# A change to a kernel

A Trainium2 kernel in Tile. Each change is traced through the code before it is run; then its result is given, and at the end why.

## The inputs

From the reference program:

~~~python
D_MODEL = 2048
BATCH = 1
SEQ = 512
DEPTH = 1
N_META = 16
SB_HEADS = 8
SB_HEAD_DIM = D_MODEL // 16
SB_WIDTH = SB_HEADS * SB_HEAD_DIM
POOL_WINDOWS = (2, 4, 8, 16)
POOL_GROUPS = len(POOL_WINDOWS)
POOL_WIDTH = D_MODEL // 2
POOL_GROUP_DIM = POOL_WIDTH // POOL_GROUPS
Q_BLOCK = 128
RMS_EPS = 1e-6
IN_SIZES = (SB_WIDTH, SB_WIDTH, SB_WIDTH, SB_WIDTH, POOL_WIDTH, POOL_WIDTH, D_MODEL, D_MODEL)
IN_COLS = sum(IN_SIZES)
DEPTH_2 = 2
MIX_WIDTH = D_MODEL
EPS = 1e-6
BLOCK = 128
NEG = -1e30
SWA_WIDTH = MIX_WIDTH // 2
SWA_HEAD_DIM = 64
SWA_Q_HEADS = SWA_WIDTH // SWA_HEAD_DIM
SWA_KV_HEADS = 2
SWA_GROUP = SWA_Q_HEADS // SWA_KV_HEADS
WINDOW = 128
MLA_WIDTH = MIX_WIDTH - SWA_WIDTH
MLA_V_DIM = 128
MLA_HEADS = MLA_WIDTH // MLA_V_DIM
MLA_NOPE_DIM = 128
MLA_ROPE_DIM = 64
MLA_QK_DIM = MLA_NOPE_DIM + MLA_ROPE_DIM
Q_LORA_RANK = 384
KV_LORA_RANK = 256
ROPE_THETA = 10000.0
A_Q = SWA_Q_HEADS * SWA_HEAD_DIM
A_KV = SWA_KV_HEADS * SWA_HEAD_DIM
A_GATE = SWA_WIDTH
def setup_inputs(seed=0):
    out = dict(first_inputs(seed))
    for name, value in second_inputs(seed + 1).items():
        if name != "x":
            out[name + "_2"] = value
    return out
def setup_inputs(seed=0):
    import zlib
    import numpy as np
    out = dict(_drawn_inputs(seed))
    spreads = {}
    factors = {'meta_tokens': 2.995,
     'norm_gain': 5.166,
     'attn_norm_g_2': 7.321,
     'swa_sinks_2': 29.784,
     'q_a_norm_g_2': 8.0,
     'kv_a_norm_g_2': 8.0,
     'final_norm_g_2': 8.096}
    for name, (base, spread) in spreads.items():
        noise = np.random.default_rng([zlib.crc32(name.encode()), seed]).standard_normal(out[name].shape)
        drawn = base * np.exp(spread * noise) if base else spread * noise
        out[name] = __import__('jax').numpy.asarray(drawn.astype(out[name].dtype))
    for name, factor in factors.items():
        out[name] = (out[name] * factor).astype(out[name].dtype)
    return out
~~~

## The kernel

This version passes the check below. Parts that the changes do not touch are left out, as marked.

~~~python
import numpy as np
import concourse.bass as bass
import concourse.tile as tile
from concourse import mybir
F32 = mybir.dt.float32
F32R = mybir.dt.float32r
AF = mybir.ActivationFunctionType
ALU = mybir.AluOpType
AX = mybir.AxisListType
PSUM = bass.MemoryType.PSUM
DRAM = bass.MemoryType.DRAM
P = 128
D = 2048
KT = D // P
S = 512
META = 16
NT = S + META
EPS = 1e-6
CH = 1024
STAGE_BUFS = 5
H_BUFS = 3
L_BUFS = 3
AHEAD = 2
U_BUFS = 79
HALF = META + S // 2
UW = 2 * HALF
EVEN_ODD = [*range(0, KT, 2), *range(1, KT, 2)]
SIDE_BANKS = 4
STEP = 2500
C_ID, C_MASK, C_TRI, C_END = 0, 128, 256, 384
L_COS, L_SIN, L_D, L_END = 0, 512, 1024, 1536
V_NG, V_FG, V_G0, V_G1, V_FG2, V_PS, V_QA, V_KV, V_SK, V_END = 0, 16, 32, 48, 64, 80, 88, 94, 98, 130
ZC0 = [0, 112, 240, 368, 496]
ZW = [512, 400, 272, 144, 16]
ZN = [128, 128, 128, 128, 16]
def mmcost(n):
    return max(108.0, 216.0 * n / 512)
class Unit:
    def __init__(self, chunks, body):
        self.chunks = chunks
        self.body = body
class Job:
    def __init__(self, load=None, src=None, frees=(), half=False):
        self.load, self.src, self.frees, self.half = load, src or self, frees, half
        self.after = self.later = ()
        self.tile = None
        self.w = load.shape[-1] if load is not None else src.w
class Flush:
    def __init__(self, unit):
        self.unit = unit
class Group:
    def __init__(self, blocks, X, evacs, cols, meta=0):
        self.b, self.X, self.evacs, self.cols, self.meta = blocks, X, evacs, cols, meta
class K:
    def __init__(self, nc, tc, ins, out):
        self.nc, self.tc, self.i, self.out = nc, tc, ins, out
        self.clock = 0.0
        self.gens = []
        self.side_live = 0
        self.hold = None
        self.held = []
    def U(self, name, dt=F32):
        return self.up.tile([P, UW], dt, tag="u", name=name)
    def UR(self, name):
        return self.U(name, F32R)
    def small(self, name):
        return self.smp.tile([P, 4], F32, tag="sm", name=name)
    def bank(self, name):
        return self.pp.tile([P, 512], F32, tag="b", name=name)
    def side_bank(self, name):
        self.side_live += 1
        return self.bank(name)
    def done(self, n=1):
        self.side_live -= n
    def start(self, gen, ready=0.0):
        g = [gen, self.clock + ready, 0, False]
        self.gens.append(g)
        return g
    def advance(self, g):
        try:
            cost, delay, need = next(g[0])
            self.clock += cost
            g[1] = self.clock + delay
            g[2] = need
        except StopIteration:
            g[3] = True
            self.gens.remove(g)
    def poll(self):
        for g in list(self.gens):
            if g[1] <= self.clock and self.side_live + g[2] <= SIDE_BANKS:
                self.advance(g)
        if self.held and self.hold[3]:
            self.release()
    def need(self, *gs):
        for g in gs:
            while not g[3]:
                if self.side_live + g[2] > SIDE_BANKS:
                    others = [x for x in self.gens if x is not g]
                    self.advance(others[0])
                else:
                    self.advance(g)
    def run(self, plan):
        plan = self.expand(plan)
# ... lines 104 to 122 left out
    def fetch(self, n):
        while self.di < min(n, len(self.jobs)):
            j = self.jobs[self.di]
            if j.load is not None:
                if self.raw >= STAGE_BUFS:
                    break
                self.raw += 1
                t = j.tile = self.wp.tile([P, CH], F32, tag="ws", bufs=STAGE_BUFS, name="ws")
                cuts = [0, 256, j.w] if self.di == 0 else [0, j.w]
                for a, b in zip(cuts, cuts[1:]):
                    self.nc.sync.dma_start(t[:, a:b], j.load[:, a:b])
            self.di += 1
    def ahead(self, n):
        n = min(n, len(self.jobs))
        while self.si < n:
# ... lines 138 to 142 left out
            h = self.wp.tile([P, CH], F32R, tag="wh", bufs=H_BUFS, name="wh")
# ... lines 144 to 149 left out
            else:
                l = self.wp.tile([P, CH], F32R, tag="wl", bufs=L_BUFS, name="wl")
# ... lines 152 to 161 left out
            for x, y in late:
                self.nc.gpsimd.dma_start(x.tile[:, :w], y, accum_op=ALU.add)
            self.si += 1
    def chunk(self):
        self.ahead(self.ci + 1 + AHEAD)
        self.fetch(self.si + STAGE_BUFS)
        w = self.split_w.pop(self.ci)
        self.ci += 1
        return w
# ... lines 171 to 199 left out
        q5.after = ((p1, p6),)
# ... lines 201 to 204 left out
            def body():
                wh, wl = self.chunk()
                if first:
                    st[region] = self.bank("g" + region)
                o = st[region][:, c0 - lom:c1 - lom] if c0 < mid else st[region][:, lo - lom:mid - lom]
                mm = nc.tensor.matmul
                nj = len(g.X)
                for part in range(2):
                    for n in range(nj):
                        xh, xl, oh, ol = g.X[n][op]
                        xh, xl = xh[:, oh + c0:oh + c1], xl[:, ol + c0:ol + c1]
                        sl = slice(n * P, n * P + P)
                        if part == 0:
                            mm(o, wh[:, sl], xh, start=first and n == 0, stop=False, skip_group_check=True)
                            mm(o, wh[:, sl], xl, start=False, stop=False, skip_group_check=True)
                        else:
                            mm(o, wl[:, sl], xh, start=False, stop=n == nj - 1, skip_group_check=True)
                        if n % 4 == 3 or part == 0 and n % 2:
                            yield 4 * 118
                after(st[region])
# ... lines 225 to 228 left out
        def after1(a):
            st["y0"], st["y1"] = self.U("y0"), self.U("y1")
            nc.scalar.copy(st["y0"][:, two], a[:, main])
            if g.meta:
                nc.scalar.copy(st["y0"][:, hi:hi + g.meta], a[:, :g.meta])
        def after2(a):
            nc.scalar.copy(st["y0"][:, one], a[:, wide])
        def after5(c):
            nc.vector.tensor_tensor(st["y1"][:, two], c[:, main], st["y0"][:, two], ALU.subtract)
        def after6(b):
            y = st["y1"]
            nc.vector.tensor_tensor(y[:, lo:mid], b[:, main], st["y0"][:, two], ALU.add)
            if g.meta:
                nc.vector.tensor_tensor(y[:, lom:lo], b[:, :g.meta], st["y0"][:, hi:hi + g.meta], ALU.add)
        def after3(c):
            v = st["y1"][:, one]
            nc.vector.tensor_tensor(v, c[:, wide], v, ALU.subtract)
        def after7(b):
            w = st["y1"][:, two]
            nc.vector.tensor_tensor(w, w, b[:, main], ALU.subtract)
            g.evacs[1](st["y1"])
        def after4(b):
            nc.vector.tensor_tensor(st["y0"][:, two], b[:, main], st["y0"][:, two], ALU.add)
            g.evacs[0](st["y0"])
# ... lines 253 to 256 left out
    def mm3(self, out, a, b, start, stop, skip=False):
        (ah, al), (bh, bl) = a, b
        mm = self.nc.tensor.matmul
        mm(out, ah, bh, start=start, stop=False, skip_group_check=skip)
        mm(out, ah, bl, start=False, stop=False, skip_group_check=skip)
        mm(out, al, bh, start=False, stop=stop, skip_group_check=skip)
    def low(self, l, src, h, eng=None):
        (eng or self.nc.vector).tensor_tensor(l, src, h.bitcast(F32), ALU.subtract)
    def split(self, h, l, src, eng=None):
        self.nc.scalar.copy(h, src)
        self.low(l, src, h, eng)
# ... lines 268 to 291 left out
    def evacuate(self, f, b):
        if self.hold is not None and not self.hold[3]:
            self.held.append((f, b))
            if sum(len(x) if isinstance(x, list) else 1 for _, x in self.held) >= 6:
                self.release()
        else:
            f(b)
    def release(self):
        self.need(self.hold)
        self.hold = None
        for f, b in self.held:
            f(b)
        self.held.clear()
# ... lines 305 to 308 left out
        def body():
            if pre:
                pre()
            if ntok <= 512:
                b = self.bank("pm")
                outs = [(b[:, :ntok], lo, lo + ntok)]
            else:
                h = ntok // 2
                b = [self.bank("pm"), self.bank("pm2")]
                outs = [(b[0][:, :h], lo, lo + h), (b[1][:, :h], lo + h, lo + ntok)]
            for c in range(len(chunks)):
                w = self.chunk()
                yield from self.gemm(w, kts[c * 8:c * 8 + 8], rhs, outs, c == 0, c == len(chunks) - 1)
            self.evacuate(evac, b)
        return Unit(chunks, body)
    def pair_unit(self, srcs, rhs, evacs, lo=0, kts=list(range(KT))):
        chunks = [s[:, c * CH:c * CH + CH] for c in range(2) for s in srcs]
        def body():
            bs = [self.bank("pm") for _ in srcs]
            for c in range(2):
                for n, b in enumerate(bs):
                    w = self.chunk()
                    yield from self.gemm(w, kts[c * 8:c * 8 + 8], rhs, [(b[:, :S], lo, lo + S)], c == 0, c == 1)
                    if c == 1:
                        self.evacuate(evacs[n], b)
        return Unit(chunks, body)
    def rsqrt(self, ms, out, n, cost=0):
        nc = self.nc
        y = self.U("rsy")
        t = self.U("rst")
        nc.scalar.activation(y[:, :n], ms[:, :n], AF.Ln)
        nc.scalar.activation(y[:, :n], y[:, :n], AF.Exp, scale=-0.5)
        yield cost, 2500, 0
        nc.vector.tensor_tensor(t[:, :n], y[:, :n], y[:, :n], ALU.mult)
        nc.vector.scalar_tensor_tensor(t[:, :n], t[:, :n], -0.5, ms[:, :n], ALU.mult, ALU.mult)
        nc.vector.scalar_tensor_tensor(out[:, :n], t[:, :n], 1.5, y[:, :n], ALU.add, ALU.mult)
    def colsum(self, accs, n, name, ones=None):
        accs = accs if isinstance(accs, list) else [accs]
        pcs = [(0, n)] if n <= 512 else [(0, n // 2), (n // 2, n)]
        r = []
        for a, b in pcs:
            ps = self.side_bank(name)
            for x, acc in enumerate(accs):
                self.nc.tensor.matmul(ps[:, :b - a], self.ones if ones is None else ones, acc[:, a:b], start=x == 0, stop=x == len(accs) - 1)
            r.append((ps, a, b))
        return r
# ... lines 355 to 367 left out
    def halves(self, acc, n):
        h, l = self.UR("ach"), self.UR("acl")
        self.split(h[:, :n], l[:, :n], acc[:, :n])
        return [h, l]
    def addto(self, acc, src, n, first):
        if first:
            self.nc.gpsimd.tensor_copy(acc[:, :n], src[:, :n])
        else:
            self.nc.gpsimd.tensor_tensor(acc[:, :n], acc[:, :n], src[:, :n], ALU.add)
    def sigmoid_of(self, p, n=S):
        nc = self.nc
        e = self.U("sg")
        nc.vector.tensor_scalar(e[:, :n], p, -80.0, None, ALU.max)
        nc.scalar.activation(e[:, :n], e[:, :n], AF.Exp, scale=-1.0)
        nc.scalar.activation(e[:, :n], e[:, :n], AF.Ln, bias=1.0)
        nc.scalar.activation(e[:, :n], e[:, :n], AF.Exp, scale=-1.0)
        return e
    def build(self):
        nc, tc, i = self.nc, self.tc, self.i
        with tc.tile_pool(name="cst", bufs=1) as cp, tc.tile_pool(name="wp", bufs=1, reuse_waits="tile") as self.wp, \
                tc.tile_pool(name="up", bufs=U_BUFS, reuse_waits="tile") as self.up, \
                tc.tile_pool(name="smp", bufs=16, reuse_waits="tile") as self.smp, \
                tc.tile_pool(name="pp", bufs=8, space=PSUM, reuse_waits="tile") as self.pp, \
                tc.tile_pool(name="dp", bufs=1, space=DRAM) as self.dp, tc.manual_schedule():
            nc.scalar.preload_act_table_set("natural_log_exp_and_others")
            self.vec = cp.tile([P, V_END], F32, name="vec")
            self.cst = cp.tile([P, C_TRI], F32, name="cst")
            self.ident = self.cst[:, C_ID:C_ID + P]
            self.maskneg = self.cst[:, C_MASK:C_MASK + P]
            self.ones = cp.tile([P, P], F32, name="ones")
            nc.vector.memset(self.ones, 1.0)
            self.trir = cp.tile([P, 2 * P], F32R, name="trir")
            self.rsb = cp.tile([P, NT], F32, name="rsb")
            self.v4 = [cp.tile([16, 2, P], F32R, name=f"v4_{n}") for n in range(2)]
            self.xs = [self.dp.tile([KT, P, S], F32, name=f"xs{n}") for n in range(2)]
            self.smd = self.dp.tile([2 * KT, P, S], F32, name="smd")
            self.oad = [self.dp.tile([8, P, S], F32, name=f"oad{n}") for n in range(2)]
            self.opd = [self.dp.tile([8, P, S], F32, name=f"opd{n}") for n in range(2)]
# ... lines 406 to 410 left out
    def vcol(self, base, n):
        return self.vec[:, base + n:base + n + 1]
    def block1(self, plan):
# ... lines 414 to 416 left out
        def load():
            acc = [self.U("acc0"), self.U("acc1")]
            xts = {}
            for n, kt in enumerate(EVEN_ODD):
                if n in (1, 8, 12):
                    self.fetch((1, 8, 12).index(n) + 1)
                xt = xts[kt] = self.U("xt")
                nc.sync.dma_start(xt[:, :NT], i["xT"][kt])
                if n == 0:
                    nc.sync.dma_start(self.vec, i["vec"])
            done = []
            def scale_x():
                kt = EVEN_ODD[len(done)]
                done.append(kt)
                xt = xts[kt]
                h, l = self.UR("xh"), self.UR("xl")
                g = self.vcol(V_NG, kt)
                nc.scalar.activation(h[:, :NT], xt[:, :NT], AF.Copy, scale=g)
                nc.vector.scalar_tensor_tensor(l[:, :NT], xt[:, :NT], g, h[:, :NT].bitcast(F32), ALU.mult, ALU.subtract)
                self.X[kt] = (h, l)
# ... lines 437 to 441 left out
            def sums():
                tri = self.U("tri")
                nc.sync.dma_start(self.cst, i["cst"][:, :C_TRI])
                nc.sync.dma_start(tri[:, :P], i["cst"][:, C_TRI:])
                for kt in range(KT):
                    sq = self.U("sq")
                    nc.scalar.activation(sq[:, :NT], xts[kt][:, :NT], AF.Square)
                    a, e = acc[kt % 2], (nc.gpsimd, nc.vector)[kt % 2]
                    if kt < 2:
                        e.tensor_copy(a[:, :NT], sq[:, :NT])
# ... lines 452 to 460 left out
        def build(xts):
            for j in range(KT // 2):
# ... lines 463 to 467 left out
                nc.vector.tensor_tensor(a[:, HALF:NT], x0[:, HALF:NT], x1[:, HALF:NT], ALU.subtract)
                nc.gpsimd.tensor_tensor(b[:, HALF:NT], x0[:, META:HALF], x0[:, HALF:NT], ALU.subtract)
                nc.vector.tensor_scalar(a[:, :META], x0[:, :META], -1.0, None, ALU.mult)
                nc.vector.tensor_tensor(a[:, META:HALF], a[:, HALF:NT], x0[:, META:HALF], ALU.subtract)
                nc.vector.tensor_tensor(b[:, :HALF], x1[:, :HALF], a[:, :HALF], ALU.add)
                yield 0, 900, 0
                h, l = self.UR("sh"), self.UR("sl")
                self.split(h[:, :NT], l[:, :NT], a[:, :NT])
                s4 = self.UR("s4")
                self.split(s4[:, :HALF], s4[:, HALF:], b[:, :HALF])
                b3.append(b)
                X0, X1 = self.X[2 * j], self.X[2 * j + 1]
# ... lines 480 to 483 left out
        def build3():
            self.need(st["build"])
            for j, b in enumerate(b3):
                h, l = self.X[2 * j]
                c = slice(HALF, NT)
                self.split(h[:, c], l[:, c], b[:, c])
            self.X.clear()
        X = self.X
        XS = self.XS = []
        b3 = []
        hd = [dict() for _ in range(8)]
        self.oa, self.op = [None] * 8, [None] * 8
        def wt(n):
            return i["w_in"][n]
        def rs_mult(y, c=1.0, lo=META):
            nc.vector.scalar_tensor_tensor(y[:, lo:NT], y[:, lo:NT], c, self.rsb[:, lo:NT], ALU.mult, ALU.mult)
        def gate_gen(y, done):
            yield 0, 0, 0
            e, p = self.U("sg"), y[:, META:NT]
            nc.vector.tensor_scalar(e[:, :S], p, -80.0, None, ALU.max)
            yield 0, 1500, 0
# ... lines 505 to 507 left out
            yield 0, 500, 0
            nc.scalar.activation(e[:, :S], e[:, :S], AF.Exp, scale=-1.0)
            yield 0, 1500, 0
            nc.gpsimd.tensor_tensor(e[:, :S], p, e[:, :S], ALU.mult)
            done(e)
        def ev_gate(d, key):
            def f(y):
                rs_mult(y)
                d["g", key] = self.start(gate_gen(y, lambda e: d.__setitem__(key, e)), 1500)
            return f
        def split_gen(y, lo, done, eng=None):
            yield 0, 0, 0
            h, l = self.UR("eh"), self.UR("el")
            nc.scalar.copy(h[:, :NT - lo], y[:, lo:NT])
            yield 0, 1000, 0
            self.low(l[:, :NT - lo], y[:, lo:NT], h[:, :NT - lo], eng)
            done((h, l))
        def ev_q(d):
            def f(y):
                rs_mult(y, P ** -0.5)
                d["gq"] = self.start(split_gen(y, META, lambda r: d.__setitem__("q", r)), 1500)
            return f
        def ev_k(d):
            def f(y):
                rs_mult(y, 1.0, 0)
                def done(r):
                    d["k"] = r
                    self.need(d["gq"])
                    d["gen"] = self.start(self.stick(d))
                self.start(split_gen(y, 0, done, nc.gpsimd), 1500)
            return f
        def ev_v(d):
            def f(y):
                rs_mult(y, 1.0, 0)
                d["v"] = y
            return f
        def group(n0, n1, evacs, meta=0):
            blocks = [i["w_in"][n][:, c:c + CH] for n in (n0, n1) for c in (0, CH)]
            return Group(blocks, XS, evacs, (META, HALF, NT), meta)
        def sig(n, p):
            self.start(sig_gen(n, p), 1500)
        def sig_gen(n, p):
            yield 0, 0, 0
            e = self.U("sg")
            nc.vector.tensor_scalar(e[:, :S], p, -80.0, None, ALU.max)
            yield 0, 1500, 0
            nc.scalar.activation(e[:, :S], e[:, :S], AF.Exp, scale=-1.0)
            yield 0, 500, 0
            nc.scalar.activation(e[:, :S], e[:, :S], AF.Ln, bias=1.0)
            yield 0, 500, 0
            nc.scalar.activation(e[:, :S], e[:, :S], AF.Exp, scale=-1.0)
            nc.sync.dma_start(self.smd[n], e[:, :S])
        def ev_m(n):
            def f(b):
                p = self.U("p")
                nc.vector.tensor_tensor(p[:, :S], b, self.rsb[:, META:NT], ALU.mult)
                sig(n, p[:, :S])
            return f
        def sv_m(n):
            def f(y):
                rs_mult(y)
                sig(n, y[:, META:NT])
            return f
        us, gps, ug = {}, {}, {}
        def ev_u(t):
            def f(u):
                rs_mult(u, 1.0, 0)
                ug[t] = self.start(pool_gen(t, u), 1500)
            return f
        def pool_gen(t, u):
            yield 0, 0, 0
            g = t // 2
            w = 2 << g
            cur, k = u, 1
            while k < w:
                nx = self.U("win")
                lo = META - w + 2 * k
                nc.gpsimd.tensor_tensor(nx[:, lo:NT], cur[:, lo:NT], cur[:, lo - k:NT - k], ALU.add)
                cur, k = nx, 2 * k
                yield 0, 1400, 0
            pl = self.U("pl")
            nc.vector.scalar_tensor_tensor(pl[:, :S], cur[:, META:NT], 1.0 / w, u[:, META:NT], ALU.mult, ALU.subtract)
            yield 0, 1000, 0
            h, l = self.UR("plh"), self.UR("pll")
            nc.scalar.copy(h[:, :S], pl[:, :S])
            yield 0, 1000, 0
            self.low(l[:, :S], pl[:, :S], h[:, :S])
            us[t] = (h, l)
        def spill_gen(t, src, dst):
            yield 0, 0, 0
            h, l = self.UR("sph"), self.UR("spl")
            nc.scalar.copy(h[:, :S], src[:, :S])
            nc.sync.dma_start(dst[0][t], h[:, :S].bitcast(F32))
            yield 0, 1000, 0
            self.low(l[:, :S], src[:, :S], h[:, :S])
            nc.sync.dma_start(dst[1][t], l[:, :S].bitcast(F32))
        def mix(g):
            chunks = [i["w_pl"][g]]
            def body():
                w = self.chunk()
                self.need(ug.pop(2 * g), ug.pop(2 * g + 1), gps["g", 2 * g], gps["g", 2 * g + 1])
                rhs = [us.pop(2 * g), us.pop(2 * g + 1)]
                for e in range(2):
                    b = self.bank("pm")
                    yield from self.gemm(w, [0, 1], rhs, [(b, 0, S)], True, True, off=e * P, stride=2 * P)
                    t = 2 * g + e
                    o = self.U("opf")
                    nc.vector.scalar_tensor_tensor(o[:, :S], b, self.vcol(V_PS, t), gps.pop(t)[:, :S], ALU.mult, ALU.mult)
                    self.start(spill_gen(t, o, self.opd), 1500)
            return Unit(chunks, body)
        def reload(dst, src, ts):
            def f():
                for t in ts:
                    h, l = dst[t] = self.UR("rh"), self.UR("rl")
                    nc.sync.dma_start(h[:, :S].bitcast(F32), src[0][t])
                    nc.sync.dma_start(l[:, :S].bitcast(F32), src[1][t])
            return f
        self.spill_gen = spill_gen
        NP = 8
        plan.append(load)
        plan.append(self.pair_unit([wt(48), wt(49)], X, [ev_m(0), ev_m(1)], lo=META, kts=EVEN_ODD))
        for n in range(2, NP):
            plan.append(self.unit(wt(48 + n), X, ev_m(n), lo=META, kts=EVEN_ODD))
        plan.append(build3)
        def gate_group(n):
            return [group(48 + n, 49 + n, (sv_m(n), sv_m(n + 1)))]
        ms_ = iter(range(NP, 2 * KT, 2))
        rest = []
        for g in range(4):
            a, b = 2 * g, 2 * g + 1
            rest.append([group(32 + a, 33 + a, (ev_u(a), ev_u(b)), META)])
            rest.append(gate_group(next(ms_)))
            rest.append([group(40 + a, 41 + a, (ev_gate(gps, a), ev_gate(gps, b)))])
            rest.append(gate_group(next(ms_)))
            rest.append(gate_group(next(ms_)) + ([mix(g)] if g < 3 else []))
        for h in range(8):
            d = hd[h]
            d["n"] = h
            plan.append(group(h, 24 + h, (ev_q(d), ev_gate(d, "gs"))))
            plan.append(group(8 + h, 16 + h, (ev_k(d), ev_v(d)), META))
            for x in rest[h * 5 // 2:(h + 1) * 5 // 2]:
                plan += x
        def attention_done():
            self.need(*list(self.gens))
            reload(self.oa, self.oad, range(8))()
        plan.append(Flush(mix(3)))
        plan.append(XS.clear)
        plan.append(attention_done)
        merged = [None] * KT
        sm = {}
        def pre_s(base, n):
            def f():
                for j in ([0, 1] if n == 0 else [n + 1] if n + 1 < KT else []):
                    sm[base + j] = self.U("sm")
                    nc.sync.dma_start(sm[base + j][:, :S], self.smd[base + j])
            return f
        def ev_ya(n):
            def f(b):
                merged[n] = self.U("mg")
                nc.vector.tensor_tensor(merged[n][:, :S], b, sm.pop(n)[:, :S], ALU.mult)
            return f
        for n in range(KT):
            plan.append(self.unit(i["w_au"][n], self.oa, ev_ya(n), pre=pre_s(0, n)))
            if n in (3, 7):
                plan.append(reload(self.op, self.opd, range(n - 3, n + 1)))
        ms = []
        def ev_yp(n):
            def f(b):
                if n == 0:
                    self.oa.clear()
                t, mg = self.U("yp"), merged[n]
                nc.vector.tensor_tensor(t[:, :S], b, sm.pop(KT + n)[:, :S], ALU.mult)
                nc.vector.tensor_tensor(t[:, :S], t[:, :S], mg[:, :S], ALU.add)
                h, l = self.UR("mh"), self.UR("ml")
                self.split(h[:, :S], l[:, :S], t[:, :S])
                ms.append((h, l))
                merged[n] = None
            return f
        for n in range(KT):
            plan.append(self.unit(i["w_pu"][n], self.op, ev_yp(n), pre=pre_s(KT, n)))
        acc = {}
        def ev_out(n):
            def f(b):
                if n == 0:
                    self.op.clear()
                    acc[0], acc[1] = self.U("acc1"), self.U("acc2")
                xr, hs, fg = xres.pop(n), self.U("hs"), self.U("fgx")
                nc.vector.tensor_tensor(hs[:, :S], b, xr[:, :S], ALU.add)
                nc.scalar.activation(fg[:, :S], hs[:, :S], AF.Copy, scale=self.vcol(V_FG, n))
                nc.sync.dma_start(self.xs[0][n], fg[:, :S])
                h, l = self.UR("xh"), self.UR("xl")
                g = self.vcol(V_G0, n)
                nc.scalar.activation(h[:, :S], fg[:, :S], AF.Copy, scale=g)
                nc.vector.scalar_tensor_tensor(l[:, :S], fg[:, :S], g, h[:, :S].bitcast(F32), ALU.mult, ALU.subtract)
                for a, t in ((0, hs), (1, fg)):
                    sq = self.U("sq")
                    nc.scalar.activation(sq[:, :S], t[:, :S], AF.Square)
                    self.addto(acc[a], sq, S, n == 0)
                self.X.append((h, l))
            return f
        xres = {}
        def pre_x(n):
            def f():
                xres[n] = self.U("xr")
                nc.sync.dma_start(xres[n][:, :S], i["xT"][n][:, META:])
            return f
        for n in range(KT):
            plan.append(self.unit(i["w_out"][n], ms, ev_out(n), pre=pre_x(n)))
        def rms2():
            ms.clear()
            self.norm = self.hold = self.start(self.rms_both(acc))
# ... lines 719 to 739 left out
        acc.clear()
    def stick(self, d):
        nc = self.nc
        mm = nc.tensor.matmul
        q, k, v = d.pop("q"), d.pop("k"), d.pop("v")
        yield 0, 3000, 2
        self.need(d["g", "gs"])
        ps, p4 = self.side_bank("pv"), self.side_bank("pv4")
        for b in range(4):
            nc.tensor.transpose(ps[:, b * P:b * P + P], v[:, b * P:b * P + P], self.ident)
        nc.tensor.transpose(p4[:16, :P], v[:, 4 * P:NT], self.ident)
        vh, vl = self.UR("vh"), self.UR("vl")
        nc.scalar.copy(vh[:, :S], ps)
        self.low(vl[:, :S], ps, vh[:, :S])
        v4 = self.v4[d["n"] % 2]
        nc.scalar.copy(v4[:, 0], p4[:16, :P])
        self.low(v4[:, 1], p4[:16, :P], v4[:, 0])
        del v
        self.done(2)
        yield 5 * 109, 3000, 1
        z, sp, am, cum, spf, spa, af = {}, {}, {}, {}, {}, {}, {}
        rest = [self.UR("sph"), self.UR("spl")], [self.UR("ah"), self.UR("al")], [self.UR("ch"), self.UR("cl")]
        off = {2: 0, 3: 272, 4: 416}
        def place(which, b):
            if b >= 2:
                return [t[:ZN[b], off[b]:off[b] + ZW[b]] for t in rest[which]]
            return [t[:, :ZW[b]] for t in (self.UR("sh"), self.UR("sl"))]
        def mask(t, b):
            dw = min(112 if b == 0 else P, ZW[b])
            base = META if b == 0 else 0
            nc.gpsimd.affine_select(t[:ZN[b], :dw], t[:ZN[b], :dw], [[1, dw]], ALU.is_gt, 0.0, base=base, channel_multiplier=-1)
        def scores(b):
            nb, w, c0 = ZN[b], ZW[b], ZC0[b]
            z[b] = self.side_bank("z")
            o = z[b][:nb, :w]
            ks, qs = slice(b * P, b * P + nb), slice(c0, S)
            self.mm3(o, (k[0][:, ks], k[1][:, ks]), (q[0][:, qs], q[1][:, qs]), True, True, True)
            a = spa[b] = self.U("spa")[:nb, :w]
            nc.scalar.activation(a, o, AF.Abs)
            nc.scalar.activation(a, a, AF.Exp, scale=-1.0)
            nc.scalar.activation(a, a, AF.Ln, bias=1.0)
            return 3 * mmcost(w)
        def soft(b):
            nb, w = ZN[b], ZW[b]
            s = spf[b] = spa.pop(b)
            nc.vector.scalar_tensor_tensor(s, z[b][:nb, :w], 0.0, s, ALU.max, ALU.add)
            mask(s, b)
            return 0
        def halves(b):
            s = spf[b]
            sp[b] = place(0, b)
            self.split(sp[b][0], sp[b][1], s, nc.gpsimd if b < 2 else None)
            if b == 4:
                cum[4] = sp[4]
            elif b:
                n2 = ZN[b + 1]
                nc.gpsimd.tensor_tensor(s[:n2, P:], s[:n2, P:], spf.pop(b + 1), ALU.add)
            return 0
        def later(b):
            cum[b] = place(2, b)
            self.split(cum[b][0], cum[b][1], spf[b])
            return 0
        def weights(b):
            nb, w = ZN[b], ZW[b]
            o = z.pop(b)
            c = 0
            parts = [(sp.pop(b), b, self.trir[:nb, :nb])]
            if b < 4:
                parts.insert(0, (cum.pop(b + 1), b + 1, self.trir[:ZN[b + 1], P:P + nb]))
            for t, b2, lhs in parts:
                lo = ZC0[b2] - ZC0[b]
                for x in range(2):
                    mm(o[:nb, lo:lo + ZW[b2]], lhs, t[x], start=False, stop=b2 == b and x == 1, skip_group_check=True)
                    c += mmcost(ZW[b2])
            a = af[b] = self.U("af")[:nb, :w]
            dg = o[:nb, :min(112 if b == 0 else P, w)]
            nc.vector.tensor_scalar(dg, dg, 0.0, None, ALU.min)
            nc.scalar.activation(a, o[:nb, :w], AF.Exp)
            self.done()
            mask(a, b)
            return c
        def probs(b):
            am[b] = place(1, b)
            self.split(am[b][0], am[b][1], af.pop(b))
            return 0
        W, Z = weights, scores
        for ops, need in (
            (((Z, 4), (Z, 3)), 1),
            (((soft, 4), (soft, 3), (Z, 2)), 1),
            (((halves, 4), (halves, 3), (soft, 2), (Z, 1)), 0),
            (((later, 3), (halves, 2), (soft, 1)), 0),
            (((later, 2), (halves, 1), (W, 4), (W, 3)), 1),
            (((later, 1), (Z, 0), (probs, 4), (probs, 3)), 0),
            (((W, 2), (soft, 0)), 0),
            (((W, 1), (halves, 0), (probs, 2)), 0),
            (((probs, 1),), 0),
            (((W, 0),), 0),
            (((probs, 0),), 1),
        ):
            c = 0
            for f, b in ops:
                c += f(b)
            yield c, STEP, need
        k = q = None
        yield 0, 1500, 1
        spf.clear()
        rest[0].clear()
        rest[2].clear()
        o = self.side_bank("o")
        c = 0
# ... lines 850 to 857 left out
        yield c, 1500, 0
        yield from self.spill_gen(d["n"], t, self.oad)
    def layer(self, plan, l):
        nc, i = self.nc, self.i
        X = self.X
        w2 = i["w_in_2"][l]
        st = {}
        def rs_ready():
            if self.norm is not None:
                self.need(self.norm)
                self.norm = None
        def scaled(b, name, c=1.0):
            rs_ready()
            t = self.U(name)
            nc.vector.scalar_tensor_tensor(t[:, :S], b, c, self.rsb[:, :S], ALU.mult, ALU.mult)
            return t
        def ev_ka(b):
            t = scaled(b, "kf")
            st["K"] = []
            for kv in range(2):
                hh, ll = self.UR("khh"), self.UR("kll")
                src = t[64 * kv:64 * kv + 64, :S]
                own, oth = slice(64 * kv, 64 * kv + 64), slice(64 - 64 * kv, 128 - 64 * kv)
                nc.scalar.copy(hh[own, :S], src)
                nc.scalar.copy(hh[oth, :S], src)
                self.low(ll[own, :S], src, hh[own, :S])
                self.low(ll[oth, :S], src, hh[own, :S])
                st["K"].append((hh, ll))
        def ev_va(b):
            st["gv"] = self.start(va_gen(scaled(b, "vf")))
# ... lines 888 to 903 left out
        def stack(t):
            sa, sb = self.UR("sa"), self.UR("sb")
            nc.scalar.copy(sa[:64, :S], t[:64, :S])
            nc.scalar.copy(sb[64:, :S], t[64:, :S])
            self.low(sa[64:, :S], t[:64, :S], sa[:64, :S])
            self.low(sb[:64, :S], t[64:, :S], sb[64:, :S])
            return sa, sb
        qs = {}
        self.ya = ya = []
        def ev_qa(n):
            def f(b):
                qs[n] = stack(scaled(b, "qf", 64 ** -0.5))
            return f
        def gate(b):
            p, gs = scaled(b, "p"), self.U("gs")
            e = self.sigmoid_of(p[:, :S])
            nc.gpsimd.tensor_tensor(gs[:, :S], p[:, :S], e[:, :S], ALU.mult)
            return gs
        def ev_ga(n):
            def f(b):
                self.need(st["gv"])
                self.swa_last = self.start(self.swa(l, n, qs.pop(n), gate(b), st["K"][n // 4], st["V"][n // 4], ya), 3000)
            return f
        def constants(**which):
            def f():
                for name, c in which.items():
                    t = self.U("lc")
                    nc.sync.dma_start(t[:, :S], i["lay"][:, c:c + S])
                    setattr(self, name, t)
            return f
        plan.append(self.pair_unit([w2[8], w2[9]], X, [ev_ka, ev_va]))
        plan.append(constants(dist=L_D))
# ... lines 936 to 941 left out
        def ev_c(key, n, last):
            def f(b):
                t = scaled(b, "cf")
                if n == 0:
                    accs[key] = self.U("cacc")
                sq = self.U("sq")
                nc.scalar.activation(sq[:, :S], t[:, :S], AF.Square)
                self.addto(accs[key], sq, S, n == 0)
                cf[key].append(t)
                if last:
                    st["g" + key] = self.start(norm_c(key))
            return f
        def norm_c(key):
# ... lines 955 to 960 left out
            for n in range(nf):
                t = cf[key][n]
                h, lo = self.UR("cnh"), self.UR("cnl")
                nc.vector.scalar_tensor_tensor(t[:, :S], t[:, :S], self.vcol(base, n), rc[:, :S], ALU.mult, ALU.mult)
                self.split(h[:, :S], lo[:, :S], t[:, :S])
                cn[key].append((h, lo))
            cf[key].clear()
            yield 0, 0, 0
        def rope(x, n, use):
            t1, t2 = self.U("rp1"), self.U("rp2")
            yield 0, 800, 0
            nc.gpsimd.tensor_tensor(t1[:n, :S], x[:n, :S], self.cos[:n, :S], ALU.mult)
            for a in range(0, n, 32):
                o = a + 32 if a % 64 == 0 else a - 32
                nc.vector.tensor_tensor(t2[o:o + 32, :S], x[a:a + 32, :S], self.sin[a:a + 32, :S], ALU.mult)
            yield 0, 2500, 0
            nc.gpsimd.tensor_tensor(t1[:n, :S], t1[:n, :S], t2[:n, :S], ALU.add)
            yield 0, 1500, 0
            use(t1)
# ... lines 980 to 982 left out
            def body():
                b = self.bank("pm")
                for c in range(2):
                    w = self.chunk()[0]
                    for n in range(8):
                        for p in range(2):
                            mm = nc.tensor.matmul
                            mm(b, w[:, n * P:n * P + P], X[8 * c + n][p][:, :S], start=c + n + p == 0, stop=c + n + p == 9)
                        yield 2 * mmcost(S)
                rs_ready()
                x, t = self.U("krf"), self.U("krt")
                nc.scalar.copy(t[:64, :S], b[64:])
                nc.vector.tensor_tensor(x[:64, :S], b[:64], t[:64, :S], ALU.add)
                nc.vector.tensor_tensor(x[:64, :S], x[:64, :S], self.rsb[:64, :S], ALU.mult)
                def use(r):
                    h, lo = self.UR("krh"), self.UR("krl")
                    nc.scalar.copy(h[:64, :S], r[:64, :S])
                    nc.scalar.copy(h[64:, :S], r[:64, :S])
                    self.low(lo[:64, :S], r[:64, :S], h[:64, :S])
                    self.low(lo[64:, :S], r[:64, :S], h[:64, :S])
                    st["KR"] = (h, lo)
                st["gr"] = self.start(rope(x, 64, use))
            return Unit(chunks, body)
        plan.append(constants(cos=L_COS, sin=L_SIN))
# ... lines 1007 to 1012 left out
        def ev_gb(n):
            def f(b):
                gb[n] = gate(b)
            return f
# ... lines 1017 to 1020 left out
        def head(h):
            hh, ll = self.UR("mh"), self.UR("ml")
            def f(b):
                nc.scalar.copy(hh[:, :S], b)
                self.low(ll[:, :S], b, hh[:, :S])
            return (hh, ll), f
# ... lines 1027 to 1029 left out
            def body():
                if n == 0:
                    self.need(st["gq"], st["gk"], st["gr"])
                cq, ck = cn["q"], cn["k"]
                d = {}
                pr[n] = d
                c = self.chunk()
                b = self.bank("pm")
                yield from self.gemm(c, [0, 1, 2], cq, [(b, 0, S)], True, True)
                x = self.U("qrf")
                nc.scalar.copy(x[:, :S], b)
                def use(r):
                    d["qr"] = stack(r)
                d["gr"] = self.start(rope(x, P, use))
                b = self.bank("pm")
                d["qn0"], f = head(0)
                yield from self.gemm(c, [0, 1, 2], cq, [(b, 0, S)], True, True, off=384)
                f(b)
                c = self.chunk()
                b = self.bank("pm")
                d["kn0"], f = head(0)
                yield from self.gemm(c, [0, 1], ck, [(b, 0, S)], True, True, off=512)
                f(b)
                vs = []
                for half in range(2):
                    b = self.bank("pm")
                    for t in range(2):
                        ts = slice((2 * half + t) * P, (2 * half + t) * P + P)
                        for kt in range(2):
                            ws = slice(kt * 256, kt * 256 + 256)
                            self.mm3(b[:, t * 256:t * 256 + 256], (ck[kt][0][:, ts], ck[kt][1][:, ts]),
                                     (c[0][:, ws], c[1][:, ws]), kt == 0, kt == 1)
                        yield 6 * 109
                    pv, f = head(0)
                    f(b)
                    vs.append(pv)
                d["v"] = vs
                self.start(self.mla(l, 2 * n, d, st["KR"], gb.pop(2 * n), yb), 8000)
                c = self.chunk()
                b = self.bank("pm")
                d["qn1"], f = head(1)
                yield from self.gemm(c, [0, 1, 2], cq, [(b, 0, S)], True, True)
                f(b)
                b = self.bank("pm")
                d["kn1"], f = head(1)
                yield from self.gemm(c, [0, 1], ck, [(b, 0, S)], True, True, off=384)
                f(b)
                self.start(self.mla(l, 2 * n + 1, d, st["KR"], gb.pop(2 * n + 1), yb), 8000)
                if n == 3:
                    cn["q"].clear()
                    cn["k"].clear()
            return Unit(chunks, body)
        part = {}
        def ev_wa(n):
            def f(b):
                xr = xres.pop(n)
                part[n] = self.U("part")
                nc.vector.tensor_tensor(part[n][:, :S], b, xr[:, :S], ALU.add)
            return f
        xres = {}
        def pre_x(n):
            def f():
                for j in ([0, 1] if n == 0 else [n + 1] if n + 1 < KT else []):
                    xr = xres[j] = self.U("xr")
                    nc.sync.dma_start(xr[:, :S], self.xs[l][j])
                    if l == 0:
                        nc.gpsimd.tensor_tensor(xr[:, :S], xr[:, :S], self.rs1, ALU.mult)
            return f
        def clear_x():
            self.need(self.swa_last)
            X.clear()
            st.pop("K")
            st.pop("V")
        plan.append(clear_x)
        wo = i["w_out_2"][l]
        at = {0: [0], 3: [1], 7: [2], 10: [3]}
# ... lines 1106 to 1110 left out
        def drain():
            ya.clear()
            self.need(*list(self.gens))
            ybl.extend(yb[n] for n in range(8))
            yb.clear()
        plan.append(drain)
        acc = {}
        def ev_wb(n):
            def f(b):
                if n == 0:
                    acc[0] = self.U("xacc")
                x = self.U("x1")
                nc.vector.tensor_tensor(x[:, :S], b, part.pop(n)[:, :S], ALU.add)
                sq = self.U("sq")
                nc.scalar.activation(sq[:, :S], x[:, :S], AF.Square)
                self.addto(acc[0], sq, S, n == 0)
                nc.sync.dma_start(self.xs[1][n], x[:, :S])
                h, lo = self.UR("xh"), self.UR("xl")
                g = self.vcol(V_G1, n)
                nc.scalar.activation(h[:, :S], x[:, :S], AF.Copy, scale=g)
                nc.vector.scalar_tensor_tensor(lo[:, :S], x[:, :S], g, h[:, :S].bitcast(F32), ALU.mult, ALU.subtract)
                X.append((h, lo))
# ... lines 1133 to 1136 left out
            def end():
                ybl.clear()
                self.norm = self.hold = self.start(self.rms_gen(acc.pop(0), S, D, self.rsb))
            plan.append(end)
            return
        H = S // 2
        NL = H_BUFS
        xg, kept, rests = {}, {}, []
        def ev_last(n, lo, hi):
            def f(b):
                if n == 0:
                    acc[0] = self.U("xacc")
                w = hi - lo
                x, sq = self.U("x2"), self.U("sq")
                nc.vector.tensor_tensor(x[:, :w], b[:, :w], part[n][:, lo:hi], ALU.add)
                def rest():
                    yield 0, 1200, 0
                    nc.scalar.activation(sq[:, :w], x[:, :w], AF.Square)
                    if n == 0:
                        nc.gpsimd.tensor_copy(acc[0][:, lo:hi], sq[:, :w])
                    elif n < KT - 1:
                        nc.gpsimd.tensor_tensor(acc[0][:, lo:hi], acc[0][:, lo:hi], sq[:, :w], ALU.add)
                    for t in range(lo // H, hi // H):
                        key = n // 2, t
                        if key not in xg:
                            xg[key] = self.U("xg")
                        c = t * H - lo
                        nc.scalar.activation(xg[key][:, n % 2 * H:n % 2 * H + H], x[:, c:c + H], AF.Copy, scale=self.vcol(V_FG2, n))
                rests.append(self.start(rest()))
                if n == KT - 1:
                    self.need(*rests)
                    g = self.start(finish(lo // H, [acc[0][:, lo:hi], sq]))
                    if hi == S:
                        self.need(g)
            return f
        def store(t, n, x):
            dst = self.out[2 * n:2 * n + 2].rearrange("a p c -> p a c")[:, :, t * H:t * H + H]
            (nc.sync, nc.scalar)[n % 2].dma_start(dst, x[:, :S].rearrange("p (a c) -> p a c", a=2))
        def finish(t, accs):
            rs = self.U("rsl")
            late = []
            yield from self.rms_gen(accs, H, D, rs, 0 if t else 500, True)
            for n in range(KT // 2):
                x = xg.pop((n, t))
                x3 = x[:, :S].rearrange("p (a c) -> p a c", a=2)
                eng = nc.gpsimd if n in ((1, 4, 6) if t else (0, 3)) else nc.vector
                eng.tensor_tensor(x3, x3, rs[:, :H].unsqueeze(1).to_broadcast([P, 2, H]), ALU.mult)
                late.append((n, x))
# ... lines 1185 to 1190 left out
        def half(n, t):
            def body():
                if not t:
                    kept[n] = self.chunk()
                b = self.bank("pm")
                yield from self.gemm(kept[n], range(8), ybl, [(b[:, :H], t * H, t * H + H)], True, True)
                ev_last(n, t * H, t * H + H)(b)
            return Unit([] if t else [wo[n][:, CH:]], body)
# ... lines 1199 to 1203 left out
    def swa(self, l, n, S2, gs, kk, vv, ya):
# ... lines 1205 to 1210 left out
        for a in range(2):
# ... lines 1212 to 1237 left out
            for qb in range(4):
                t = pb[qb // 2][:, (qb % 2) * 256:(qb % 2) * 256 + 256]
                nc.gpsimd.tensor_scalar(t, t, sm[:, qb:qb + 1], 1.0, ALU.mult, ALU.mult)
            pr[a] = pb
        S2 = None
# ... lines 1243 to 1247 left out
            def tr(kb, qb):
                half = 0 if qb == kb + 1 or kb == 0 and qb == 0 else 1
                c = (kb % 2) * 256 + (qb - kb) * P
                s = (qb % 2) * 256 + half * P
                nc.tensor.transpose(t[kb // 2][:, c:c + P], pb[qb // 2][:, s:s + P], self.ident)
# ... lines 1253 to 1268 left out
        for a in range(2):
# ... lines 1270 to 1277 left out
            nc.vector.tensor_tensor(y[r, :S], o[r], t[r, :S], ALU.add)
        nc.gpsimd.tensor_tensor(y[:, :S], y[:, :S], gs[:, :S], ALU.mult)
        self.done(2)
        yield 16 * 109, 4000, 0
        self.split(h[:, :S], lo[:, :S], y[:, :S], nc.gpsimd)
        ya.append((h, lo))
    def mla(self, l, hd, d, kr, gs, yb):
# ... lines 1285 to 1325 left out
        for qb in (3, 2, 0, 1):
            bk, c0 = place[qb]
            t = pb[bk][:, c0:c0 + (qb + 1) * P]
            nc.gpsimd.tensor_scalar(t, t, sm[:, qb:qb + 1], 1.0, ALU.mult, ALU.mult)
        yield 0, 5000, 3
        where = {0: (0, 0), 1: (1, 0), 3: (1, 384), 2: (2, 0)}
# ... lines 1332 to 1362 left out
        yield c, 1500, 0
        self.split(h[:, :S], lo[:, :S], y[:, :S], nc.gpsimd)
        yb[hd] = (h, lo)
def layouts(v):
    c = np.ascontiguousarray
    f = np.float32
    def coltiles(w, n):
        k = w.shape[0] // P
        return c(w[:, :n * P].reshape(k, P, n, P).transpose(2, 1, 0, 3).reshape(n, P, k * P))
    def cols(g):
        return g.reshape(-1, P).T
# ... lines 1374 to 1419 left out
    lay[:, L_COS:L_COS + S] = np.tile(cs, (4, 1))
# ... lines 1421 to 1423 left out
def kernel(**inputs):
    import concourse.bacc as bacc
    from concourse.bass_utils import run_bass_kernel_spmd
    arrays = layouts({n: np.asarray(t) for n, t in inputs.items()})
    nc = bacc.Bacc("TRN2", target_bir_lowering=False, num_devices=1, dynamic_dma_scratch_size=4096)
    ins = {n: nc.dram_tensor(n, t.shape, mybir.dt.from_np(t.dtype), kind="ExternalInput").ap() for n, t in arrays.items()}
    out = nc.dram_tensor("out", (KT, P, S), F32, kind="ExternalOutput").ap()
    with tile.TileContext(nc) as tc:
        K(nc, tc, ins, out).build()
    res = run_bass_kernel_spmd(nc, [arrays], core_ids=[0])
    o = res.results[0]["out"].reshape(D, S)
    return np.ascontiguousarray(o.T).reshape(1, S, D)
~~~

## The check

Each version is built for the chip and then run in the instruction-level simulator with its race detector on. The run must end, and the outputs must be finite and agree with the reference within bounds. A version can fail by a data race, a semaphore race, a deadlock, NaN or inf, wrong values, a read of memory that it has not written, or a refusal by the build. The simulator fills memory that was never written with NaN and refuses most reads of bytes that still belong to an earlier tile. Tile gives a tile its slot at its first write; tiles of one tag take their slots in the order in which the code first writes them, while other ready work may be reordered; a deadlock over slots is found when the kernel is built.

## Change 1, to the kernel above

~~~diff
--- before.py
+++ after.py
@@ -17,16 +17,16 @@
 NT = S + META
 EPS = 1e-6
 CH = 1024
-STAGE_BUFS = 5
+STAGE_BUFS = 6
 H_BUFS = 3
 L_BUFS = 3
 AHEAD = 2
-U_BUFS = 79
+U_BUFS = 77
 HALF = META + S // 2
 UW = 2 * HALF
 EVEN_ODD = [*range(0, KT, 2), *range(1, KT, 2)]
 SIDE_BANKS = 4
-STEP = 2500
+STEP = 4000
 C_ID, C_MASK, C_TRI, C_END = 0, 128, 256, 384
 L_COS, L_SIN, L_D, L_END = 0, 512, 1024, 1536
 V_NG, V_FG, V_G0, V_G1, V_FG2, V_PS, V_QA, V_KV, V_SK, V_END = 0, 16, 32, 48, 64, 80, 88, 94, 98, 130
@@ -556,7 +556,7 @@
             nc.scalar.activation(e[:, :S], e[:, :S], AF.Ln, bias=1.0)
             yield 0, 500, 0
             nc.scalar.activation(e[:, :S], e[:, :S], AF.Exp, scale=-1.0)
-            nc.sync.dma_start(self.smd[n], e[:, :S])
+            nc.scalar.dma_start(self.smd[n], e[:, :S])
         def ev_m(n):
             def f(b):
                 p = self.U("p")
@@ -597,10 +597,11 @@
             yield 0, 0, 0
             h, l = self.UR("sph"), self.UR("spl")
             nc.scalar.copy(h[:, :S], src[:, :S])
-            nc.sync.dma_start(dst[0][t], h[:, :S].bitcast(F32))
+            nc.scalar.dma_start(dst[0][t], h[:, :S].bitcast(F32))
             yield 0, 1000, 0
             self.low(l[:, :S], src[:, :S], h[:, :S])
-            nc.sync.dma_start(dst[1][t], l[:, :S].bitcast(F32))
+            yield 0, 1500, 0
+            nc.scalar.dma_start(dst[1][t], l[:, :S].bitcast(F32))
         def mix(g):
             chunks = [i["w_pl"][g]]
             def body():
@@ -635,21 +636,21 @@
         rest = []
         for g in range(4):
             a, b = 2 * g, 2 * g + 1
-            rest.append([group(32 + a, 33 + a, (ev_u(a), ev_u(b)), META)])
-            rest.append(gate_group(next(ms_)))
-            rest.append([group(40 + a, 41 + a, (ev_gate(gps, a), ev_gate(gps, b)))])
-            rest.append(gate_group(next(ms_)))
-            rest.append(gate_group(next(ms_)) + ([mix(g)] if g < 3 else []))
+            rest.append(gate_group(next(ms_)) + gate_group(next(ms_)))
+            rest.append([group(32 + a, 33 + a, (ev_u(a), ev_u(b)), META),
+                         group(40 + a, 41 + a, (ev_gate(gps, a), ev_gate(gps, b)))])
+            if g == 3:
+                rest[-1].append(reload(self.oa, self.oad, range(6)))
+            rest[-1] += gate_group(next(ms_)) + ([mix(g)] if g < 3 else [])
         for h in range(8):
             d = hd[h]
             d["n"] = h
             plan.append(group(h, 24 + h, (ev_q(d), ev_gate(d, "gs"))))
             plan.append(group(8 + h, 16 + h, (ev_k(d), ev_v(d)), META))
-            for x in rest[h * 5 // 2:(h + 1) * 5 // 2]:
-                plan += x
+            plan += rest[h]
         def attention_done():
             self.need(*list(self.gens))
-            reload(self.oa, self.oad, range(8))()
+            reload(self.oa, self.oad, range(6, 8))()
         plan.append(Flush(mix(3)))
         plan.append(XS.clear)
         plan.append(attention_done)
@@ -788,7 +789,7 @@
         def halves(b):
             s = spf[b]
             sp[b] = place(0, b)
-            self.split(sp[b][0], sp[b][1], s, nc.gpsimd if b < 2 else None)
+            self.split(sp[b][0], sp[b][1], s)
             if b == 4:
                 cum[4] = sp[4]
             elif b:
~~~

### Trace

1. Hunks, in order.
   - Constants: `STAGE_BUFS` 5→6 (tag "ws"), `U_BUFS` 79→77 (tag "u"), `STEP` 2500→4000 (the delay after each `stick` step).
   - `sig_gen`: the store to `smd` moves from the sync queue to the scalar queue.
   - `spill_gen`: both stores move to the scalar queue, and a `yield 0, 1500, 0` precedes the second one.
   - Plan: `rest` becomes eight lists, one per head. `rest[7]` gets `reload(self.oa, self.oad, range(6))` before its last gate group, and `attention_done` reloads only heads 6 and 7.
   - `halves(b)` in `stick`: the low part always goes to VectorE, where b < 2 used gpsimd.

2. SBUF space, per partition.
   - A "u" tile is `UW` = 2·272 = 544 floats, 2176 bytes; 77 of them take 167552.
   - "ws" takes 6·4096 = 24576, and "wh" with "wl" takes 6·4096 = 24576.
   - Constants: `vec` 520, `cst` 1024, `ones` 512, `trir` 1024, `rsb` 2112, `v4` 2·1024 = 2048, together 7240. The small pool takes 256 unpadded.
   - The sum is 224200. The same sum before the change is 79·2176 + 20480 + 24576 + 7240 + 256 = 224456. The total falls by 256 bytes, and the padding is the same in both versions. Space closes.

3. Are the moved stores legal? The Trainium skill's page "DMA: Bandwidth & Descriptors" lets ACT issue plain DMAs through HWDGE. These stores have equal dtypes on both sides (`bitcast(F32)`) and go from SBUF to DRAM. `smd`, `oad` and `opd` are pool tiles, so the store on ACT and the later load on sync are ordered by a generated completion wait, not by queue. In `spill_gen` the generator keeps `l` alive over the new yield. These hunks close.

4. `halves` on VectorE: `self.low(l, src, h)` subtracts fp32 SBUF operands. `s` and the `place` tiles for b < 2 start at partition 0. For b ≥ 2 the slices also start at partition 0, and those cases already used VectorE. Legal.

5. Is the order of `rest` complete? For g = 0..3 the lists are `rest[2g]` = two gate groups and `rest[2g+1]` = u group, gps group, gate group, and `mix(g)` for g < 3. `ms_` runs over 8, 10, ..., 30, which is 12 values, and three are drawn per g, 12 in all. `mix(g)` follows its u and gps groups. `Flush(mix(3))` still comes after `rest[7]`. Nothing is lost.

6. Does the early reload read `oad[n][t]` for t = 0..5 before the spill is emitted?
   - One product body yields for n = 1, 3, 5, 7 in part 0 and for n = 3, 7 in part 1: six yields of 472, or 2832 ns. `after1` to `after7` give seven products, so a group is about 19.8 µs.
   - Head 5's `stick` starts after `ev_k` of its k/v group. Before the reload come `rest[5]` (three groups and `mix(2)`), head 6 (two), `rest[6]` (two), head 7 (two) and two groups of `rest[7]`: 11 groups, about 218 µs.
   - A `stick` takes 1.5+1+3+3 µs, then 11·4 = 44 µs, then about 5 µs of tail with the spill, plus matmul cost: roughly 65 to 70 µs. Head 5 is written well before. No unwritten read.

7. Do successive sticks overlap more with `STEP` 4000? The shortest head period is four groups, about 79 µs, against 65 to 70 µs. Two sticks hardly meet, so the bank gating in `poll` with `SIDE_BANKS` = 4 is not newly strained.

8. What else is alive when the reload allocates its tiles? If head 7's stick starts near the end of head 7's k/v group, two groups lie between that and the reload: 39.6 µs plus the stick's own matmul time, about 44 µs. By then about 10 µs have gone to the split and transposes. At 4 µs plus cost per step, seven or eight of the eleven steps have run. Its end is about 20 µs away, so it is in flight.

9. Count "u" tiles whose last access comes after the reload.
   - `XS` is still read by the gate group after the reload. Seven operands, high and low, half a tile each, for eight pairs: per j these are `X[2j]` (2), `X[2j+1]` (2), `sh`, `sl` and `s4`, so 7·8 = 56. The `XS` appends are left out, but these are the tiles made by the printed lines, and `XS.clear` is placed after `Flush(mix(3))`.
   - `us[6]` and `us[7]`: two pairs, 4 tiles, read only by `mix(3)`. Their `pool_gen` ended during the gps group.
   - The group for `gps` 6 and 7: at least 2 tiles.
   - Stick 7 after step 8: `vh`, `vl`, `ah`, `al`, the pair `cum[1]`, the pair `sp[0]` and `af[1]`, 9 tiles. One step earlier the number is larger.
   - Sum: 56 + 4 + 2 + 9 = 71, which leaves 6 slots of 77.

10. The reload runs `self.UR("rh"), self.UR("rl")` for six t, which is 12 tiles, first written by sync DMAs. All 12 live until the `w_au` units. 71 + 12 = 83 > 77. The last gate group then wants `y0` and `y1`, and the stick still wants `am[1]`, `af[0]`, `am[0]` and its output tiles.

11. Could a later release serve the waiting reload tiles?
    - `XS` tiles release only when the products of the last gate group have read them. Those products need evacuation into `y0` and `y1`, allocated after the reload tiles in the same tag. Weight loads queued on sync also sit behind the waiting reload DMAs; at most six raw chunks and a few split ones are ahead.
    - `us` and `gps` release in `mix(3)`, later still.
    - Stick tiles release as the stick goes on, but `probs(1)` and `weights(0)` first write new "u" tiles, queued behind the reload tiles.
    - At least six releases must therefore come from instructions that wait on the reload tiles. That is a cycle over slots, which the build reports.

12. Does the passing code have slack for this? Around steps 5 and 6 the stick holds about 16 tiles. With 56 and 4 and a group's `y0` and `y1` that is about 78 of 79. The count matches the old constant closely, so there is no hidden room for 12 more with two slots fewer. In the old code the reload came after `XS.clear` and `self.need(*list(self.gens))`, when the 56 and the stick's tiles were gone.

13. What is uncertain: `run` and `expand` are left out, so the exact place where a callable between two groups executes is not shown. If it ran only after the last gate group, `XS` would be near release and the count would be close to the limit. The printed order puts it before.

14. Weighing: the moved stores, the VectorE split, the space sum and the DRAM reads close. The open fault is the early reload, 12 long-lived "u" tiles taken while `XS`, the pool results and head 7's stick are live, in a pool cut to 77. The forecast is a slot deadlock found at build.

Verdict before the run: it deadlocks (chance of passing: 33 in 100).

### Result

The version deadlocked.

~~~text
DeadlockException: Deadlock detected!
Tile rl_10400 (needed by I-10402, InstDMACopy from kernel.py::624) is waiting for a slot of tag 'u' of pool 'up' (bufs=77); all of that tag's slots are held by eh_10085, eh_9855, el_10086, el_9856, plh_10372, pll_10373, rh_10395, rh_10399, rl_10396, s4_480, s4_538, s4_586, s4_645, s4_691, s4_734, s4_782, s4_827, sg_9730, sh_476, sh_534, sh_582, sh_641, sh_687, sh_730, sh_778, sh_823, sl_477, sl_535, sl_583, sl_642, sl_688, sl_731, sl_779, sl_824, spa_10216, spa_10278, spa_10344, sph_10198, spl_10199, vh_10156, vl_10157, win_10388, xh_136, xh_142, xh_146, xh_150, xh_154, xh_158, xh_162, xh_166, [cut]
If the tiles on a line above must be live at the same time, raise bufs= for their tag or give some of them another tag.
  line 1432, in kernel: with tile.TileContext(nc) as tc:
~~~

## Trying a fix

Steps 9 to 11 found this fault: `rl_10400`, the fourth of the early reload's 12 tiles, finds all 77 slots of tag `u` held; the cut list shows the `XS` and stick tiles. The reload must follow the last `XS` readers; `attention_done` still comes after `XS.clear`.

~~~diff
--- before.py
+++ after.py
@@ -640,6 +640,4 @@
             rest.append([group(32 + a, 33 + a, (ev_u(a), ev_u(b)), META),
                          group(40 + a, 41 + a, (ev_gate(gps, a), ev_gate(gps, b)))])
-            if g == 3:
-                rest[-1].append(reload(self.oa, self.oad, range(6)))
             rest[-1] += gate_group(next(ms_)) + ([mix(g)] if g < 3 else [])
         for h in range(8):
@@ -654,4 +652,5 @@
         plan.append(Flush(mix(3)))
         plan.append(XS.clear)
+        plan.append(reload(self.oa, self.oad, range(6)))
         plan.append(attention_done)
         merged = [None] * KT
~~~

The 56 `XS` operands then have all their readers ahead of the reload, so their slots return without waiting on `rh` or `rl`. Heads 0 to 5 are still reloaded before the drain of `attention_done`. SBUF is unchanged. The risk is the last gate group with stick 7 in 77 slots; head 5 has the same group order and was passed by the build, though `pool_gen` has one window step more at g = 3. Chance of passing: 77 in 100.

The patched version passed the check.

The run confirms, for the check and not on a chip, that the patch cures the fault, with `U_BUFS` still 77. It gives up the overlap of six heads' reloads with the last gate group and `mix(3)`; they keep only their place before the drain in `attention_done`. The cause's "must follow the last `XS` readers" is too strong: no run in this document tried a shorter reload at the old place. The two hunks of the patch were run only together. That `XS.clear` and the moved reload run behind the last readers of `XS` rests on the printed order of the plan; `run` and `expand`, which carry it out, are left out.

## Why change 1 failed

Slots of a tag go in the order of first writes, as the statement of the check says. A release that needs a later tile of the same tag to be written can therefore never serve an earlier tile that waits. Before the change all eight loads stood after `XS.clear` and `self.need(*list(self.gens))`, so no instruction that still had to read `XS` or a stick's tiles came behind them.

On a chip. The build stops while the instructions are being ordered, so no program exists and nothing reaches a chip.

The trace in hindsight. Steps 10 and 11 decided it: 12 long-lived reload tiles ahead of the tiles whose use would free `XS`. The 56 of step 9 agrees with the message.

Step 8 is false: "seven or eight of the eleven steps have run". No `ch`, `ah` or `af` tile is held, so at most three had, and "about 20 µs away" fails with it: at least eight steps of 4 µs remained. Step 9 is false in "`ah`, `al`, the pair `cum[1]`, the pair `sp[0]` and `af[1]`" (of its nine stick tiles only `vh` and `vl` are held; it left out `sg_9730`, `sph`, `spl`, the `spa` tiles and the `eh`/`el` pairs), in "two pairs, 4 tiles" (one `plh`/`pll` pair) and in "Their `pool_gen` ended" (`win_10388` is live). Beside three reload tiles in 77 slots, its 71 is 74, and the 6 free slots are 3.

Step 13's doubt over the left-out `expand` is settled: the reload ran while `XS` was live. Step 12 rested on a guess; the patched version shows that 77 slots are enough once the reload stands behind `XS.clear`.

To carry over. When a load of long-lived tiles is moved ahead of the point where a large operand set is dropped, count the tag's live tiles at that point, running generators included, and check whether the pending releases need new tiles of the same tag.
